# A change to a kernel

A Trainium2 kernel in Tile. Each change is traced through the code before it is run; then its result is given, and at the end why.

## The inputs

From the reference program:

~~~python
D_MODEL = 1024
BATCH = 1
SEQ = 512
DEPTH = 1
DEC_BATCH = 8
DEC_SEQ = 4
PAST_LEN = 2048
PAGE_SIZE = 128
D_MIX = D_MODEL
D_A = D_MIX // 2
CHUNK = 128
GM_GROUPS = 4
GM_GROUP_DIM = D_A // GM_GROUPS
D_B = D_MIX - D_A
HEAD_DIM = 64
N_HEADS = D_B // HEAD_DIM
N_KV_HEADS = 2
KV_REP = N_HEADS // N_KV_HEADS
KV_W = N_KV_HEADS * HEAD_DIM
IDX_HEADS = 8
IDX_DIM = 64
TOPK_MAX = 256
Q_BLOCK = 128
PROJ_SIZES = (D_A, D_A, N_HEADS * HEAD_DIM, KV_W, KV_W, IDX_HEADS * IDX_DIM, IDX_DIM, IDX_HEADS)
P_IN = sum(PROJ_SIZES)
N_MEM = 256
MEM_HEADS = 4
MEM_HEAD_DIM = 128
D_MEM = MEM_HEADS * MEM_HEAD_DIM
PK_HEADS = 8
N_KEYS = 128
N_EXPERTS = N_KEYS * N_KEYS
KEY_DIM = 128
KEY_HALF = KEY_DIM // 2
PK_TOPK = 16
PEER_BLOCK = 128
EPS = 1e-6
kernel_name = 'hybrid_gmlp_dsa_peer_decode_step'
~~~

The reference program's inputs, by name, type and shape:

~~~text
x_prompt: float32 [1, 512, 1024]
x_sample: float32 [8, 4, 1024]
cache_k: float32 [1, 160, 128, 2, 64]
cache_v: float32 [1, 160, 128, 2, 64]
cache_kidx: float32 [1, 160, 128, 64]
cache_mem_k: float32 [1, 8, 256, 4, 128]
cache_mem_v: float32 [1, 8, 256, 4, 128]
page_table: int32 [8, 16]
mem_prompt: float32 [1, 256, 1024]
norm_mix_g: float32 [1, 1024]
w_in: float32 [1, 1024, 2376]
gm_ln_g: float32 [1, 512]
gm_ln_b: float32 [1, 512]
gm_ws: float32 [1, 4, 128, 128]
gm_bs: float32 [1, 4, 128]
w_out: float32 [1, 1024, 1024]
norm_mem_g: float32 [1, 1024]
mem_norm_g: float32 [1, 1024]
mem_wq: float32 [1, 1024, 512]
mem_wkv: float32 [1, 1024, 1024]
mem_wo: float32 [1, 512, 1024]
norm_ffn_g: float32 [1, 1024]
peer_wq: float32 [1, 1024, 1024]
peer_keys: float32 [1, 8, 2, 128, 64]
peer_u: float32 [1, 16384, 1024]
peer_v: float32 [1, 16384, 1024]
final_norm_g: float32 [1024]
~~~

## The kernel

This version passes the check below. Parts that the changes do not touch are left out, as marked.

~~~python
from contextlib import ExitStack
import concourse.bass as bass
import concourse.tile as tile
from concourse import mybir
F32 = mybir.dt.float32
F32R = mybir.dt.float32r
F16 = mybir.dt.float16
BF16 = mybir.dt.bfloat16
I32 = mybir.dt.int32
U32 = mybir.dt.uint32
AF = mybir.ActivationFunctionType
ALU = mybir.AluOpType
AX = mybir.AxisListType
PSUM = bass.MemoryType.PSUM
DRAM = bass.MemoryType.DRAM
P = 128
NP = 512
NS = 32
NT = NP + NS
KT = 8
NB = 3
ND = NB * P
EPS = 1e-6
NEG = -1.0e30
GONE = -3.0e38
M_QI, M_KIW, M_Q, M_K, M_V, M_VA, M_UA = 0, 4, 5, 9, 10, 11, 15
class Room:
    def __init__(self, ap):
        self.ap, self.at, self.slots = ap, 0, {}
    def tile(self, shape, dtype, name, tag, bufs=1):
# ... lines 31 to 42 left out
class Kernel:
    def __init__(self, ctx, tc, I, O):
        self.ctx, self.tc, self.nc, self.I, self.O = ctx, tc, tc.nc, I, O
        self.gp, self.raws = None, -1
        self.n, self.s_routed, self.s_added = 0, False, False
        self.sides, self.chosen, self.pin, self.pin_v, self.pin_r = [], {}, None, None, None
        n, rest = P - self.AHEAD, P - self.KEEP
        self.LATE = [self.KEEP + p for p in range(rest) if (p + 1) * n // rest > p * n // rest]
        self.EARLY = [i for i in range(self.KEEP, P) if i not in self.LATE] + list(range(self.KEEP))
        self.consts()
    def pool(self, name, bufs=1, space=None, stack=None, right=False):
        kw = {"side": "right"} if right else {}
        if space is not None:
            kw["space"] = space
        return (stack or self.ctx).enter_context(self.tc.tile_pool(name=name, bufs=bufs, **kw))
    def t(self, pool, shape, dtype=F32, tag=None, bufs=None):
        self.n += 1
        kw = {} if bufs is None else {"bufs": bufs}
        return pool.tile(shape, dtype, name=f"t{self.n}", tag=tag or f"u{self.n}", **kw)
# ... lines 62 to 64 left out
        self.ones = self.t(c, [P, P])
        nc.vector.memset(self.ones, 1.0)
        self.ident = self.t(c, [P, P])
# ... lines 68 to 81 left out
        self.fold = self.t(c, [P, NS])
# ... lines 83 to 88 left out
    def banks(self, stack, name, **tags):
        self.ps, self.psa = self.pool(name, space=PSUM, stack=stack), tags
    def pst(self, tag):
        if tag not in self.psa:
            tag = "pb" if "pb" in self.psa else "pa"
        return self.t(self.ps, [P, 512], F32, tag=tag, bufs=self.psa[tag])
    def rstd(self, pool, ss, n, w, rows=P):
# ... lines 96 to 107 left out
        nc.vector.tensor_tensor(o, r, q, ALU.mult)
        return o
    def squares(self, room, x, kt, st, w, bufs=2):
        sq = self.t(room, [P, w], tag=f"nsq{w if w <= NS else 's'}", bufs=bufs)
        self.nc.scalar.square(sq, x)
        for b in range(0, w, P):
            m = min(P, w - b)
            self.nc.tensor.matmul(st[:m, b // P : b // P + 1], sq[:, b : b + m], self.ones[:, :1],
                                  start=kt == 0 and b == 0, stop=kt == KT - 1, skip_group_check=True)
    def row_factors(self, pool, st, w, rb):
        nc = self.nc
        nb = (w + P - 1) // P
        if w > NS:
            self.tick(self.NORM)
        ss = self.t(pool, [P, nb], tag=f"nss{nb}", bufs=2)
        if w % P:
            nc.vector.memset(ss, 1.0)
            if w > P:
                nc.vector.tensor_copy(ss[:, : nb - 1], st[:, : nb - 1])
            nc.vector.tensor_copy(ss[: w % P, nb - 1 : nb], st[: w % P, nb - 1 : nb])
        else:
            nc.vector.tensor_copy(ss, st[:, :nb])
        r = self.rstd(pool, ss, KT * P, nb)
        done = 0
        while done < w:
            n = min(512, w - done)
            bc = self.pst("pc")
            for o in range(0, n, P):
                m = min(P, n - o)
                dg = self.t(pool, [P, P], tag="ndg", bufs=2 if w > NS else 1)
                b = (done + o) // P
                nc.vector.tensor_scalar(dg, self.ident, r[:, b : b + 1], None, ALU.mult)
                nc.tensor.matmul(bc[:, o : o + m], self.ones, dg[:, :m], start=True, stop=True)
            nc.vector.tensor_copy(rb[:, done : done + n], bc[:, :n])
            done += n
    def scaled(self, hi, lo, x, g):
        self.nc.scalar.activation(hi, x, AF.Copy, scale=g)
        self.nc.vector.scalar_tensor_tensor(lo, x, g, hi, ALU.mult, ALU.subtract)
    def folded(self, pool, src, gain, w, parts, rb, room=None):
        nc = self.nc
        st = self.pst("pc")
        for kt in range(KT):
            x = self.t(pool, [P, w], tag="fx", bufs=4 if w > NP else 2)
            nc.sync.dma_start(x, src[:, kt, :])
            g = gain[:, kt : kt + 1]
            for hi, lo, cs in parts:
                self.scaled(hi[:, kt, :], lo[:, kt, :], x[:, cs], g)
            self.squares(room or pool, x, kt, st, w, 1 if room else 2)
        self.row_factors(pool, st, w, rb)
    def split(self, hi, lo, x):
        self.nc.scalar.copy(hi, x)
        with ExitStack() as st:
            if self.pin_r is not None:
                st.enter_context(self.tc.issue_after(getattr(self.pin_r, "ins", self.pin_r)))
            self.pin_v = self.nc.vector.tensor_tensor(lo, x, hi, ALU.subtract)
    def wtile(self, pool, src, kt=KT, n=P):
        more = pool is self.pw and self.gp is not None and self.RX
        if more:
            self.raws = (self.raws + 1) % (2 + self.RX)
        raw = self.t(self.gp, [P, kt, n], tag="wraw", bufs=self.RX) if more and self.raws > 1 else self.t(pool, [P, kt, n], tag="wraw", bufs=2)
        self.nc.sync.dma_start(raw, src)
        hi = self.t(pool, [P, kt, n], F32R, tag="whi", bufs=2)
        lo = self.t(pool, [P, kt, n], F32R, tag="wlo", bufs=2)
        self.split(hi, lo, raw)
        return hi, lo
    def project(self, pool, w, tiles, parts, emit, kts=KT):
        for m in tiles:
            wh, wl = self.wtile(pool, w[m], kt=kts)
            for xh, xl, cs in parts:
                n = cs.stop - cs.start
                ps = self.pst("pa")
                for kt in range(kts):
                    self.mm3(ps[:, :n], wh[:, kt, :], wl[:, kt, :], xh[:, kt, :], xl[:, kt, :], kt == 0, kt == kts - 1)
                    if kt % self.TK == self.TK - 1:
                        self.tick(n * 3 * self.TK * 0.43e-3)
                emit(m, cs, ps[:, :n])
    def mm3(self, out, ah, al, bh, bl, first, last):
        mm = self.nc.tensor.matmul
        mm(out, ah, bh, start=first, stop=False)
        mm(out, ah, bl, start=False, stop=False)
        self.pin = mm(out, al, bh, start=False, stop=last)
    def step_side(self, side):
        raw = lambda x: x.ins if hasattr(x, "ins") else x
        with ExitStack() as st:
            if self.PIN & 1 and side[3] is not None:
                st.enter_context(self.tc.issue_after(raw(self.pin)))
            if side[3] is not None and (side[3] or self.PIN & 2):
                st.enter_context(self.tc.issue_after(raw(self.pin_v)))
            pv = self.pin_v
            d = next(side[0], None)
            self.pin_v = pv
        return d
    def tick(self, us):
        for side in list(self.sides):
            side[1] += us
            while side[2] < side[1]:
                d = self.step_side(side)
                if d is None:
                    self.sides.remove(side)
                    break
                side[2] += d
    def merged(self, *gens):
        left = [[0.0, n, iter(g)] for n, g in enumerate(gens)]
        while left:
            x = min(left)
            d = next(x[2], None)
            if d is None:
                left.remove(x)
            else:
                x[0] += d
                yield d
    def start_side(self, gen, vector=False):
        self.sides.append([gen, 0.0, 0.0, vector])
        return self.sides[-1]
    def drain_side(self, side):
        if side in self.sides:
            while self.step_side(side) is not None:
                pass
            self.sides.remove(side)
    def build(self):
        nc, I, O = self.nc, self.I, self.O
# ... lines 229 to 239 left out
        self.pw = self.pool("weights")
        dram = self.pool("scratch", space=DRAM)
        self.pq = dram.tile([4, P, 8, P], F32, name="pq")
        self.wd = dram.tile([4 * NB - 1, P, P, 32], F32, name="wd")
        self.gd = dram.tile([self.AHEAD - self.KEEP, P, ND], F32, name="gd")
        self.x2 = dram.tile([P, KT, ND], F32, name="x2")
# ... lines 246 to 264 left out
    def choose(self, pool, b, last=None):
        q = self.t(pool, [P, 8, P], tag="rq", bufs=1)
        self.nc.scalar.dma_start(q, self.pq[b])
        i, j, g = yield from self.retrieve(pool, 8, lambda S: self.key_scores(S, q), 2 if b else 1, last)
        if b:
            self.chosen[b] = i, j, g
        else:
            self.places(pool, i, j, g, self.g_ix, self.g_g)
            self.step = self.GA
            self.gath = self.start_side(self.gathers(), self.GV)
    GA = 3.0
    ORDER = "1010101R111"
    RV = True
    KEEP, MORE = 44, 19
    XB, PB, RX = 3, 3, 1
    S_AT = 0
    def phase_a(self):
        nc, I, O = self.nc, self.I, self.O
        xs = ExitStack()
        samp = ExitStack()
        s1 = self.pool("s_idx", stack=samp, right=True)
        s2 = self.pool("s_kv", stack=samp, right=True)
        self.pages(s1, s2)
        pw = self.pw
        keep, head = ExitStack(), ExitStack()
        pm = self.pool("pa_mem", stack=xs)
# ... lines 291 to 293 left out
        qiT = self.t(pm, [P, 4, NT])
# ... lines 295 to 299 left out
        rb = self.t(pk, [P, NT])
# ... lines 301 to 303 left out
        room = Room(self.t(pq, [P, 1920]))
        kiT = self.t(pa, [P, NT])
        kT = self.t(pa, [P, NT])
        v_n = self.t(pa, [P, 4, P])
# ... lines 308 to 317 left out
        def proj(m, n, out, after=None):
            def emit(mm, cs, ps):
                o = out(mm - m)[:, cs]
                nc.vector.tensor_tensor(o, ps, rb[:, cs], ALU.mult)
                if after is not None:
                    nc.scalar.activation(o, o, after)
            self.project(pw, I["wA"], range(m, m + n), parts, emit)
# ... lines 325 to 419 left out
    def half(self, k, pw, h, uT, qT):
        nc, I = self.nc, self.I
        hh, hl = h
        w = 2 * P + k * NS
        c0 = k * 2 * P
        cols = slice(c0, c0 + w)
        pr = slice(c0, c0 + 2 * P)
        loc = slice(0, 2 * P)
        part = [(hh, hl, cols)]
        for n in range(4):
            self.split(hh[:, n, :], hl[:, n, :], uT[:, n, cols])
            self.split(hh[:, 4 + n, loc], hl[:, 4 + n, loc], qT[:, n, pr])
        if k:
            for n in range(4):
                self.split(hh[:, 4 + n, 2 * P :], hl[:, 4 + n, 2 * P :], self.s_y[:, n, :])
        xT, pm = yield
        nc.sync.dma_start(xT, I["xT"][:, :, cols])
        tmp = self.t(pm, [P, 6 * w])
        room = Room(tmp)
        rb = self.t(room, [P, w], tag="nrb")
        def residual(m, cs, ps):
            nc.vector.tensor_tensor(xT[:, m, :], xT[:, m, :], ps, ALU.add)
            self.squares(room, xT[:, m, :], m, st, w)
        def norm(n, hh=hh, hl=hl):
            for kt in range(KT):
                self.scaled(hh[:, kt, :], hl[:, kt, :], xT[:, kt, :], self.gains[:, n, kt : kt + 1])
            self.row_factors(pm, st, w, rb)
        st = self.pst("pc")
        self.project(pw, I["wO"], range(8), part, residual)
        yield
        norm(1)
# ... lines 451 to 455 left out
        if k:
            sample = self.samples_memory(self.pool("s_mem", stack=mst, right=True), qm[:, :, 2 * P :])
            next(sample)
        self.project(pw, I["wMQ"], range(4), part, lambda m, cs, ps: nc.vector.tensor_tensor(qm[:, m, :], ps, rb, ALU.mult))
        sides = [self.start_side(self.memory_rows(pm, qm, self.mk, pT, Room(tmp)))]
        if k:
            sides.append(self.start_side(sample))
        yield
        while any(r in self.sides for r in sides):
# ... lines 465 to 470 left out
        mst.close()
        pm = yield
        if not k:
            tmp = self.t(pm, [P, 6 * w])
        room = Room(tmp)
        rb = self.t(room, [P, w], tag="nrb")
        st = self.pst("pc")
        self.project(pw, I["wMO"], range(8), part, residual, kts=4)
        yield
        if k:
            nc.scalar.dma_start(self.x2[:, :, P:], xT[:, :, loc])
            nc.vector.tensor_copy(self.s_x, xT[:, :, 2 * P :])
        else:
            nc.scalar.dma_start(self.x2[:, :, :P], xT[:, :, P:])
            for kt in range(KT):
                self.natural(self.g_acc[:, kt, :], xT[:, kt, :P])
            norm(2)
        if k:
            pf = self.pool("pa_fold", stack=mst)
            fold = [self.t(pf, [P, KT, w], F32R) for _ in range(2)]
            part = [(*fold, cols)]
            norm(2, *fold)
        for kt in range(KT):
            y = self.t(room, [P, w], tag="ny", bufs=2)
            nc.vector.scalar_tensor_tensor(y, xT[:, kt, :], self.gains[:, 2, kt : kt + 1], rb, ALU.mult, ALU.mult)
            if k:
                self.split(hh[:, kt, :], hl[:, kt, :], y)
                h4 = self.t(pm, [P, 4, NS], tag="h4", bufs=1)
                nc.scalar.copy(h4, y[:, 2 * P :].unsqueeze(1).to_broadcast([P, 4, NS]))
                self.natural(self.s_h[:, kt, :], h4.rearrange("p s t -> p (s t)"))
# ... lines 501 to 506 left out
        def query(m, cs, ps):
            q = self.t(late, [P, w], tag="pq", bufs=2)
            nc.vector.tensor_tensor(q, ps, rb, ALU.mult)
            nc.scalar.dma_start(self.pq[2 * k : 2 * k + 2, :, m, :].rearrange("b p t -> p b t"), q[:, loc].rearrange("p (b t) -> p b t", b=2))
            if k:
                nc.vector.tensor_copy(self.s_qp[:, m, :], q[:, 2 * P :])
        self.project(pw, I["wP"], range(8), part, query)
        mst.close()
    def next_up(self, pool, cur, up, flip, w):
# ... lines 516 to 530 left out
        nc.vector.tensor_tensor(r, r, hi.bitcast(F32), ALU.mult)
        return r
    def masks(self, pool, room, qiT, kiT, wi_n, mb):
        nc = self.nc
        scs = []
        for b in range(1, 4):
            L = (b + 1) * P
            ts = slice(b * P, b * P + P)
            sc = self.t(room, [P, L], tag=f"msc{b}")
            scs.append(sc)
            for h in range(8):
                o = (h % 2) * 64
                ps = self.pst("pb")
                nc.tensor.matmul(ps[:, :L], qiT[o : o + 64, h // 2, ts], kiT[o : o + 64, :L], start=True, stop=True)
                r = self.t(room, [P, 512], tag="mrl")[:, :L]
                nc.scalar.activation(r, ps[:, :L], AF.Relu)
                if h == 0:
                    nc.vector.tensor_scalar(sc, r, wi_n[:, b, :1], None, ALU.mult)
                else:
                    nc.vector.scalar_tensor_tensor(sc, r, wi_n[:, b, h : h + 1], sc, ALU.mult, ALU.add)
                yield self.MASK * L * 1.2e-3
            nc.vector.tensor_tensor(sc[:, L - P :], sc[:, L - P :], self.cm, ALU.add)
        return scs
    def all_masks(self, pool, room, qiT, kiT, wi_n, mb):
        scs = yield from self.masks(pool, room, qiT, kiT, wi_n, mb)
        yield from self.merged(self.mask_best(pool, scs[0], mb[1]), self.mask_search(pool, room, scs[1:], mb[2:]))
    def mask_best(self, pool, sc, m):
        nc = self.nc
        src = sc
        for k in range(16):
            m8 = self.t(pool, [P, 8], tag="m8", bufs=4)
            nc.vector.max(m8, src)
            nc.vector.match_replace(m, m8, src, imm_value=GONE)
            src = m
            yield self.MB
        nc.vector.tensor_tensor(m, m, sc, ALU.not_equal)
        nc.vector.tensor_scalar(m, m, -1.0, -NEG, ALU.add, ALU.mult)
        self.masked = max(self.masked, 1)
    MB = 0.0
    def mask_search(self, pool, room, scs, mb):
# ... lines 571 to 601 left out
        V = self.next_up(pool, cur, inc, flip, 2)
        eqs = self.t(pool, [P, 2])
        for b in range(2):
            L = (b + 3) * P
# ... lines 606 to 617 left out
    MC, MD = 0.0, 0.0
    MKF, VS, VM = 0, False, None
    MASK = 0.5
    MRL = 1
    GATE = 0
    TK = 8
    ATT = 3.0
    MATT = 5.0
    NORM = 12.0
    def natural(self, out, x):
        ps = self.pst("pb")
        self.nc.tensor.transpose(ps[:, :P], x, self.ident)
        self.nc.scalar.copy(out, ps[:, :P])
    def memory_kv(self, pw, h, rb, room):
        nc, I, O, mk, mv = self.nc, self.I, self.O, self.mk, self.mv
        with ExitStack() as st:
            pk = self.pool("memkv", stack=st)
            self.folded(pk, I["memT"], self.gains[:, 3, :], 256, [(*h, slice(0, 256))], rb, room)
            def emit(m, cs, ps):
                if m < 4:
                    nc.vector.tensor_tensor(mk[:, m, :], ps, rb, ALU.mult)
                    return
                v = self.t(room, [P, 256], tag="nsqs", bufs=1)
                nc.vector.tensor_tensor(v, ps, rb, ALU.mult)
                pt = self.pst("pb")
                for b in range(2):
                    nc.tensor.transpose(pt[:, b * P : b * P + P], v[:, b * P : b * P + P], self.ident)
                nc.scalar.copy(mv[:, :, (m - 4) * P : (m - 3) * P], pt[:, :256].rearrange("p (b d) -> p b d", b=2))
            self.project(pw, I["wKV"], range(8), [(*h, slice(0, 256))], emit)
            nc.scalar.dma_start(O["memkT"], mk)
            nc.scalar.dma_start(O["memv"].rearrange("(b p) d -> p b d", p=P), mv)
    def memory_rows(self, pm, qm, mkT, pT, room):
        nc = self.nc
        c = 128.0 ** -0.5
# ... lines 652 to 675 left out
        nc, I, O = self.nc, self.I, self.O
# ... lines 677 to 720 left out
    def attend(self, pw, qT, kT, v_n, mb):
        nc = self.nc
        keep = {}
        def scores(b, r):
            L = (b + 1) * P
            pss = [self.pst("pa") for g in range(2)]
            for g, ps in enumerate(pss):
                o = g * 64
                nc.tensor.matmul(ps[:, :L], qT[o : o + 64, r, b * P : b * P + P], kT[o : o + 64, :L], start=True, stop=True)
            return [soft(b, ps[:, :L]) for ps in pss]
        def soft(b, ps):
            sm = self.t(pw, [P, 512], tag="sm", bufs=2 * self.SKEW + 2)[:, : (b + 1) * P]
            mx = self.t(pw, [P, 1], tag="mx", bufs=4)
            nc.vector.tensor_tensor_reduce(sm, ps, mb[b], 0.125, NEG, ALU.add, ALU.max, mx)
            nm = self.t(pw, [P, 1], tag="nm", bufs=4)
            nc.vector.tensor_scalar(nm, mx, -1.0, None, ALU.mult)
            z = self.t(pw, [P, 1], tag="z", bufs=4)
            nc.scalar.activation(sm, sm, AF.Exp, bias=nm, accum_out=z)
            rz = self.t(pw, [P, 1], tag="rz", bufs=4)
            nc.vector.reciprocal(rz, z)
            nc.scalar.activation(sm, sm, AF.Copy, scale=rz)
            return sm
        def values(b, r, g, sm):
            L = (b + 1) * P
            if r == 0 and g == 0:
                keep["y"] = self.pst("pc")
            if r % 2 == 0:
                keep[g] = self.t(pw, [P, 4, 2, P], tag=f"pts{g}", bufs=self.PTB)
            yb, pts = keep["y"], keep[g]
            pt = self.pst("pb")
            for s in range(b + 1):
                nc.tensor.transpose(pt[:, s * P : s * P + P], sm[:, s * P : s * P + P], self.ident)
            nc.scalar.copy(pts[:, : b + 1, r % 2, :], pt[:, :L].rearrange("p (s t) -> p s t", t=P))
            if r % 2:
                for s in range(b + 1):
                    nc.tensor.matmul(yb[g * 64 : g * 64 + 64, (r - 1) * P : (r + 1) * P], v_n[:, s, g * 64 : g * 64 + 64],
                                     pts[:, s, :, :], start=s == 0, stop=s == b)
            if r == 3 and g == 1:
                nc.scalar.copy(qT[:, :, b * P : b * P + P], yb.rearrange("p (r t) -> p r t", r=4))
                self.attended = b + 1
        ahead = []
        for b in range(4):
            while b > self.masked:
                yield 1.0
            for r in range(4):
                ahead.append([(b, r, g, sm) for g, sm in enumerate(scores(b, r))])
                if len(ahead) > self.SKEW:
                    for x in ahead.pop(0):
                        values(*x)
                yield self.ATT * (b + 1) / 2
        for pair in ahead:
            for x in pair:
                values(*x)
            yield self.ATT * 2
    SKEW = 1
    PTB = 1
    def routed(self, ins):
        if self.RPIN:
            self.rq.append(ins)
            if len(self.rq) > self.RLAG:
                self.pin_r = self.rq.pop(0)
    RPIN, RLAG = 0, 1
    def top16(self, pool, rows, n, work):
        nc = self.nc
        for lo in range(0, len(rows), 4):
            part = rows[lo : lo + 4]
            for src, v, x in part:
                nc.vector.max(v[:, :8], src)
            ws = []
            for src, v, x in part:
                w = self.t(pool, [P, n], tag=work, bufs=4)
                nc.vector.match_replace(w, v[:, :8], src, imm_value=GONE)
                ws.append(w)
            for (src, v, x), w in zip(part, ws):
                nc.vector.max(v[:, 8:], w)
            for src, v, x in part:
                self.routed(nc.vector.max_index(x[:, :8], v[:, :8], src))
            yield 2.0
            for (src, v, x), w in zip(part, ws):
                self.routed(nc.vector.max_index(x[:, 8:], v[:, 8:], w))
            yield 1.5
    def key_scores(self, S, q):
        nc = self.nc
        for x in range(2):
            for c in range(2):
                ps = self.pst("pb")
                o = c * 64
                for i in range(4):
                    h = 4 * x + i
                    nc.tensor.matmul(ps[:, i * P : i * P + P], q[o : o + 64, h, :], self.keys[o : o + 64, h, :],
                                     start=True, stop=True)
                nc.scalar.copy(S[:, c, 4 * x : 4 * x + 4, :], ps.rearrange("p (i n) -> p i n", i=4))
    def key_scores_s(self, S, q):
        nc = self.nc
        for c in range(2):
            ps = self.pst("pb")
            o = c * 64
            for i in range(2):
                for s in range(4):
                    nc.tensor.matmul(ps[s * NS : s * NS + NS, i * P : i * P + P], q[o : o + 64, 2 * s + i, :], self.keys[o : o + 64, 2 * s + i, :],
                                     start=True, stop=True)
            nc.scalar.copy(S[:, c, :, :], ps[:, : 2 * P].rearrange("p (i n) -> p i n", i=2))
    def retrieve(self, pool, H, scores, two=2, last=None):
        nc = self.nc
        W = 16 * H
        S = self.t(pool, [P, 2, H, P], tag="rS", bufs=1)
        scores(S)
        sv = self.t(pool, [P, 2, H, 16], tag="rsv", bufs=two)
        si = self.t(pool, [P, 2, H, 16], U32, tag="rsi", bufs=1)
# ... lines 830 to 854 left out
        s2 = self.t(pool, [P, W], U32, tag="rs2", bufs=1)
# ... lines 856 to 859 left out
        pf = self.t(pool, [P, W], tag="rpf", bufs=1)
# ... lines 861 to 890 left out
        pt = self.pst("pb")
# ... lines 892 to 934 left out
    def scores(self, i, between=None):
        nc, up = self.nc, self.up
        uh, ul = self.wtile(self.uw, self.I["uT"][i])
        ps = self.pst("pa")[:, :ND]
        for kt in range(KT):
            self.mm3(ps, uh[:, kt, :], ul[:, kt, :], self.hh[:, kt, :ND], self.hl[:, kt, :ND], kt == 0, kt == KT - 1)
            if between is not None and kt % self.FINE == self.FINE - 1:
                between((kt + 1.0) / KT)
        G = self.kept[i] if i in self.kept else self.t(up, [P, ND], tag="G", bufs=2)
        nc.scalar.activation(G, ps, AF.Gelu_apprx_tanh)
        return G
    AHEAD = 100
    G_STEP = 2.9
    GV = 1
    GW, GK, GL = 3.4, 3.0, 3.0
    WB, GB = 2, 3
    LAG = 3
    PIN = 2
    TILE = 3.9
    FINE = 2
    SO = 2
    OLA = 2
    R_COST = 300.0
    def experts(self):
        nc, I = self.nc, self.I
        ust, kst, cst = ExitStack(), ExitStack(), ExitStack()
        self.wb = self.t(self.pool("gates", stack=ust, right=True), [P, P, 32])
        self.kept, more = {}, []
        def keep(n, name):
            pk = self.pool(name, stack=kst, right=True)
            for _ in range(n):
                i = len(self.kept)
                self.kept[i] = self.t(pk, [P, ND])
        keep(self.KEEP - self.MORE, "kept")
        with ExitStack() as st:
# ... lines 970 to 973 left out
            def choose(b):
                yield from self.choose(pc, b, pr)
                if b == 3:
                    cst.close()
                    keep(self.MORE, "kept_more")
            def routing():
                yield from choose(1)
                for b in range(1, 4):
                    yield from self.merged(self.spread(pr, b - 1, *self.chosen[b]), choose(b + 1) if b < 3 else ())
# ... lines 983 to 986 left out
            for n, i in enumerate(self.EARLY):
                def between(part):
                    nonlocal spent
                    while spent < (n + part) * self.R_COST / self.AHEAD and (c := next(todo, None)) is not None:
                        spent += c
                    self.tick(self.TILE * self.FINE / KT)
                while i < self.KEEP and i not in self.kept:
                    spent += next(todo)
                G = self.scores(i, between)
# ... lines 996 to 1038 left out
    def tile_out(self, vp, i, acc, first, last):
        nc, I = self.nc, self.I
# ... lines 1041 to 1043 left out
        if i in self.kept:
            G = self.kept[i]
        elif i in self.EARLY:
            G = self.t(self.up, [P, ND], tag="Gin", bufs=self.GB)
            nc.sync.dma_start(G, self.gd[self.EARLY.index(i)])
        else:
            G = self.scores(i)
# ... lines 1051 to 1058 left out
        for b in range(NB):
            c = slice(b * P, b * P + P)
            for h in range(2):
                d = slice(h * 512, h * 512 + 512)
                self.mm3(acc[b][h], ph[:, c], pl[:, c], vh[:, d], vl[:, d], first, last)
    def finish(self, pf, gain, src, t0):
        nc = self.nc
        n = len(src)
# ... lines 1067 to 1072 left out
        nc.vector.tensor_tensor(s, ss[:, :, 0], ss[:, :, 1], ALU.add)
        r = self.rstd(pf, s, KT * P, n)
        for b in range(n):
            y = self.t(pf, [P, 2, 512], tag="fy", bufs=4)
            for h in range(2):
                nc.vector.scalar_tensor_tensor(y[:, h, :], src[b][h], r[:, b : b + 1], gain[:, h * 512 : h * 512 + 512], ALU.mult, ALU.mult)
            nc.sync.dma_start(self.O["y"][t0 + b * P : t0 + b * P + P, :], y.rearrange("p h d -> p (h d)"))
    COUNT = 1.2
    SA = 0.5
    def samples(self, s1, s2):
        yield from self.sample_scores(s1, s2)
        yield from self.sample_select(s1)
        self.selected = True
        while not self.keyed:
            yield 1.0
        yield from self.sample_attend(s2, s1)
    def fetch_kv(self, s2):
        n = len(self.kv)
        if n < 16:
            kv = self.t(s2, [P, 2048], tag="kv", bufs=self.RING)
            kv = kv.rearrange("p (m x) -> p m x", m=4)
            for m in range(4):
                self.gather(kv[:, m, :], self.I["cV" if n >= 8 else "cK"], self.s_ix[:, n * 4 + m : n * 4 + m + 1])
            self.kv.append(kv)
    RING = 3
    HOLD = 10
    IDX, SY, SZ = 1.0, 6.0, 8.0
    TK = 8
    def gather(self, out, src, ix):
        self.nc.gpsimd.indirect_dma_start(out=out, out_offset=None, in_=src, in_offset=bass.IndirectOffsetOnAxis(ap=ix, axis=0))
    def pages(self, s1, s2):
        nc, I = self.nc, self.I
        pid = self.t(s1, [P, 2])
        for x, n in enumerate((64, 32)):
            for r in range(0, P, n):
                nc.gpsimd.iota(pid[r : r + n, x : x + 1], [[0, 1]], base=0, channel_multiplier=1, allow_small_or_imprecise_dtypes=True)
        pt_i = self.t(s1, [P, P], I32, tag="pt", bufs=1)
        nc.gpsimd.dma_start(pt_i, I["page_table"].rearrange("b n -> (b n)").partition_broadcast(P))
        pf = self.t(s1, [P, P])
        nc.vector.tensor_copy(pf, pt_i)
        ix, self.s_ix = self.t(s1, [P, 64], I32), self.t(s1, [P, 64], I32)
        tmp = self.t(s1, [P, P], tag="pt", bufs=1)
        for c in range(2):
            r = slice(c * 64, c * 64 + 64)
            nc.vector.tensor_scalar(tmp[r, :64], pf[r].rearrange("p (n c) -> p n c", c=2)[:, :, c], 64.0, pid[r, :1], ALU.mult, ALU.add)
        nc.vector.tensor_copy(ix, tmp[:, :64])
        for u in range(4):
            r = slice(u * 32, u * 32 + 32)
            nc.vector.tensor_scalar(tmp[r, 64:96].rearrange("p (b k) -> p b k", k=4), pf[r].rearrange("p (b u k) -> p u b k", u=4, k=4)[:, u],
                                    32.0, pid[r, 1:], ALU.mult, ALU.add)
            nc.vector.tensor_scalar(tmp[r, 96:], pf[r].rearrange("p (n u) -> p u n", u=4)[:, u], 32.0, pid[r, 1:], ALU.mult, ALU.add)
        nc.vector.tensor_copy(self.s_ix, tmp[:, 64:])
        self.kv, self.rows, self.indexed, self.keyed = [], [], False, False
        for b in range(8):
            if b % 2 == 0:
                kx = self.t(s1, [P, 4, 512], tag="S8", bufs=2) if b < 4 else self.t(s2, [P, 2048], tag="kv", bufs=self.RING).rearrange("p (b x) -> p b x", b=4)
            self.rows.append(kx[:, b % 2 * 2 : b % 2 * 2 + 2, :].rearrange("p b (m x) -> p (b m) x", x=P))
            for m in range(8):
                self.gather(self.rows[b][:, m, :], I["cI"], ix[:, b * 8 + m : b * 8 + m + 1])
        for _ in range(self.RING - 2):
            self.fetch_kv(s2)
    def sample_scores(self, s1, s2):
        nc, I = self.nc, self.I
# ... lines 1136 to 1138 left out
        for c in range(2):
            src = slice(c * 64, c * 64 + 64)
            stage = self.t(s1, [P, 8, 4, 4], tag="qst", bufs=2)
            nc.vector.tensor_copy(stage[src].rearrange("p b m t -> p m b t"), qv[src])
# ... lines 1143 to 1151 left out
        ps = self.pst("pb")
# ... lines 1153 to 1170 left out
        ps = self.pst("pb")
# ... lines 1172 to 1191 left out
        ps = self.pst("pb")
# ... lines 1193 to 1195 left out
        ps = self.pst("pb")
# ... lines 1197 to 1208 left out
        one = self.ones[:, :1].to_broadcast([P, 17 * NS])
# ... lines 1210 to 1227 left out
        nc.vector.tensor_scalar(gt, sR, thr.bitcast(F32), None, ALU.is_gt, ALU.add, accum_out=cnt[:, :1])
# ... lines 1229 to 1251 left out
    def sample_keys(self, s1, s2):
# ... lines 1253 to 1255 left out
        for g in range(2):
            r = slice(g * 64, g * 64 + 64)
            for q in range(4):
                nc.vector.tensor_scalar(qb[r, :, g, q], self.s_q[r, q].rearrange("p (b t) -> p b t", t=4), 0.125, None, ALU.mult)
        qs = self.t(s2, [P, 4, 8, 16])
        self.s_room = Room(qs.rearrange("p e b q -> p (e b q)"))
        ps = self.pst("pb")
        for e in range(4):
            perm = self.t(s1, [P, P], tag="qst", bufs=2)
            nc.vector.tensor_copy(perm.rearrange("p (u g d) -> p u g d", u=4, g=2),
                                  self.ident.rearrange("p (g e d) -> p e g d", g=2, e=4)[:, e].unsqueeze(1).to_broadcast([P, 4, 2, 16]))
            nc.tensor.matmul(ps[:, e * P : e * P + P], perm, self.s_q.rearrange("p r t -> p (r t)"), start=True, stop=True)
        for e in range(4):
            nc.scalar.activation(qs[:, e].rearrange("p b (r t) -> p r b t", r=4), ps[:, e * P : e * P + P].rearrange("p (r b t) -> p r b t", r=4, b=8),
                                 AF.Copy, scale=0.125)
        own = self.t(s2, [P, 8])
        nc.vector.tensor_reduce(own, self.ident.rearrange("p (c d) -> p c d", d=16), AX.X, ALU.add)
        yield 1.0
        while not self.indexed:
            yield 1.0
        S = [self.t(s1, [P, 4, 512], tag="S8", bufs=2) for _ in range(2)]
        self.s_S = [S[b // 4][:, b % 4, :] for b in range(8)]
        for b in range(8):
            q4 = self.t(s2, [P, 4, P], tag="q4", bufs=1)
            nc.vector.tensor_tensor(q4.rearrange("p e (c q) -> p e c q", c=8), qs[:, :, b].unsqueeze(2).to_broadcast([P, 4, 8, 16]),
                                    own.unsqueeze(1).unsqueeze(3).to_broadcast([P, 4, 8, 16]), ALU.mult)
            ps = self.pst("pb")
            for k in range(4):
                o = ps.rearrange("p (m u x) -> p u m x", m=4, u=4)[:, k]
                for e in range(4):
                    nc.tensor.matmul(o, q4[:, e], self.kv[b][:, k, e * P : e * P + P].rearrange("p (m x) -> p m x", m=4),
                                     start=e == 0, stop=e == 3)
            nc.scalar.copy(self.s_S[b], ps)
            self.fetch_kv(s2)
            yield 4.0 * self.SK
        self.keyed = True
    SK = 1.0
    def sample_attend(self, s2, s1):
        nc, I = self.nc, self.I
# ... lines 1295 to 1299 left out
        def soft(S, x, m, z):
            nm = self.t(s2, [P, 1], tag="nm", bufs=4)
            nc.vector.tensor_scalar(nm, m, -1.0, None, ALU.mult)
            nc.scalar.activation(S, x, AF.Exp, bias=nm, accum_out=z)
        to_b = self.t(s2, [P, 2, 4, 8, 4], BF16)
        of = self.identb.rearrange("p (b t c) -> p b c t", t=4, c=4)
        for h in range(2):
            nc.vector.tensor_copy(to_b[:, h], of[:, 4 * h : 4 * h + 4, 0, :].unsqueeze(2).to_broadcast([P, 4, 8, 4]))
        def front(b):
            ps = self.pst("pb")
            to_c = self.t(s2, [P, 4, 8, 4], BF16, tag="toc", bufs=2)
            nc.vector.tensor_copy(to_c, of[:, b].unsqueeze(2).to_broadcast([P, 4, 8, 4]))
            nc.tensor.matmul(ps, to_c.rearrange("p c x t -> p (c x t)"), sel[:, : 16 * NS], start=True, stop=True)
            S = self.s_S[b]
            nc.vector.tensor_tensor_reduce(S, ps, S, 1.0, 2 * NEG, ALU.add, ALU.max, mz[:, 0, b : b + 1])
            soft(S, S, mz[:, 0, b : b + 1], mz[:, 1, b : b + 1])
            return S
        def turn(S):
            A = self.t(s1, [P, 4, 4, NS], tag="A", bufs=3)
            ps = self.pst("pb")
            for m in range(4):
                nc.tensor.transpose(ps[:, m * P : m * P + P], S[:, m * P : m * P + P], self.ident)
            nc.scalar.copy(A.rearrange("p m c q -> p (m c q)"), ps)
            return A
        def values(b, A):
            po = self.pst("pb")
            for m in range(4):
                for c in range(4):
                    nc.tensor.matmul(po[c * NS : c * NS + NS, :P], A[:, m, c, :], self.kv[8 + b][:, c, m * P : m * P + P],
                                     start=m == 0, stop=m == 3)
            nc.scalar.copy(part(b), po[:, :P])
            self.fetch_kv(s2)
        ps = self.pst("pb")
# ... lines 1333 to 1343 left out
        ps = self.pst("pb")
# ... lines 1345 to 1348 left out
        A = turn(nxt)
        partn = self.t(s1, [P, 2, P], tag="qst", bufs=2)
        for b in range(8):
# ... lines 1352 to 1360 left out
            if b < 7:
                A = turn(nxt)
# ... lines 1363 to 1365 left out
        X = self.t(s2, [P, 4, 20])
# ... lines 1367 to 1371 left out
        ps = self.pst("pb")
        nc.tensor.matmul(ps[:, :80], fold4, X.rearrange("p c x -> p (c x)"), start=True, stop=True)
        R = self.t(s2, [P, 5, 2, 8])
# ... lines 1375 to 1377 left out
        M = self.t(s2, [P, 8])
# ... lines 1379 to 1384 left out
        Z = self.t(s2, [P, 8])
# ... lines 1386 to 1410 left out
    def samples_memory(self, sm, qm):
        nc, I = self.nc, self.I
        def alone(x, b, n):
            o = self.t(sm, [P, n, NS], tag=f"al{n}", bufs=2)
            nc.gpsimd.memset(o, 0.0)
            nc.vector.tensor_copy(o[:, :, b * 4 : b * 4 + 4], x[:, :, b * 4 : b * 4 + 4])
            return o
        def fetch(n):
            if n < 16:
                own = n % ring < self.SMB
                t = self.t(sm, [P, 1024], tag="smkv", bufs=self.SMB) if own else self.t(self.gp, [P, 1024], tag="grow", bufs=self.LAG + 1)
                if n < 8:
                    nc.sync.dma_start(t.rearrange("p (h m) -> p h m", h=4), I["cMK"][n])
                else:
                    nc.sync.dma_start(t.rearrange("p (j d) -> p j d", j=2), I["cMV"][n - 8].rearrange("(j p) d -> p j d", p=P))
                mem.append(t)
# ... lines 1427 to 1431 left out
        ps = self.pst("pa")
# ... lines 1433 to 1441 left out
        A = self.t(sm, [P, 256])
# ... lines 1443 to 1448 left out
        ps = self.pst("pb")
# ... lines 1450 to 1464 left out
        ps = self.pst("pb")
        nc.tensor.transpose(ps[:, :P], oN, self.ident)
        self.split(self.hh[:, :4, ND:], self.hl[:, :4, ND:], ps[:, :P].rearrange("p (h t) -> p h t", h=4))
    SM = 1.5
    SMB = 2
    def gathers(self):
        nc, I, pool = self.nc, self.I, self.gp
        flat = lambda t: t.rearrange("p k d -> p (k d)")
        U, V = I["u"], I["v"].rearrange("i j k d -> (i j) (k d)")
# ... lines 1474 to 1502 left out
    def sample_route(self):
        with ExitStack() as st:
            pr = self.pool("s_route", stack=st)
            i, j, g = yield from self.retrieve(pr, 2, lambda S: self.key_scores_s(S, self.s_qp))
            self.places(pr, i, j, g, self.s_ie, self.s_ge)
        self.s_routed = True
    def sample_end(self):
        nc, I = self.nc, self.I
        sx, x, acc = self.lp, self.s_x, self.s_acc
        ps = self.pst("pb")
        for kt in range(KT):
# ... lines 1514 to 1518 left out
        st = self.pst("pc")
        for kt in range(KT):
            self.squares(sx, x[:, kt, :], kt, st, NS)
        rb = self.t(sx, [P, NS])
        self.row_factors(sx, st, NS, rb)
        for kt in range(KT):
            nc.vector.scalar_tensor_tensor(y[:, kt, :], x[:, kt, :], gain[:, kt : kt + 1], rb, ALU.mult, ALU.mult)
        nc.sync.dma_start(self.O["ysT"], y)
    def places(self, pool, i, j, g, ix, gg):
        nc = self.nc
        e = self.t(pool, [P, i.shape[-1]])
        nc.vector.scalar_tensor_tensor(e, i, 128.0, j, ALU.mult, ALU.add)
        nc.vector.tensor_copy(ix, e)
        nc.vector.tensor_copy(gg, g)
def _layouts(i):
    import numpy as np
    A = np.ascontiguousarray
    i = {k: np.asarray(v) for k, v in i.items()}
    def gain(g):
        return g.reshape(KT, P).T
    def wtiles(w):
        k, n = w.shape
        return A(w.reshape(k // P, P, n // P, P).transpose(2, 1, 0, 3))
# ... lines 1542 to 1571 left out
_OUTS = {
# ... lines 1573 to 1575 left out
def _results(o):
    import numpy as np
    A = np.ascontiguousarray
    kv = lambda x, n: A(x.T).reshape(n)
# ... lines 1580 to 1593 left out
def kernel(**inputs):
# ... lines 1595 to 1599 left out
    arrays, I, O = {}, {}, {}
    for name, a in _layouts(inputs).items():
        arrays[f"in_{name}"] = a
        I[name] = nc.dram_tensor(f"in_{name}", a.shape, mybir.dt.from_np(a.dtype), kind="ExternalInput").ap()
    for name, shape in _OUTS.items():
        O[name] = nc.dram_tensor(f"out_{name}", shape, F32, kind="ExternalOutput").ap()
# ... lines 1606 to 1611 left out
~~~

## The check

Each version is built for the chip and then run in the instruction-level simulator with its race detector on. The run must end, and the outputs must be finite and agree with the reference within bounds. A version can fail by a data race, a semaphore race, a deadlock, NaN or inf, wrong values, a read of memory that it has not written, or a refusal by the build. The simulator fills memory that was never written with NaN and refuses most reads of bytes that still belong to an earlier tile. Tile gives a tile its slot at its first write; tiles of one tag take their slots in the order in which the code first writes them, while other ready work may be reordered; a deadlock over slots is found when the kernel is built.

## Change 1, to the kernel above

~~~diff
--- before.py
+++ after.py
@@ -539,16 +539,19 @@
             sc = self.t(room, [P, L], tag=f"msc{b}")
             scs.append(sc)
             for h in range(8):
-                o = (h % 2) * 64
-                ps = self.pst("pb")
-                nc.tensor.matmul(ps[:, :L], qiT[o : o + 64, h // 2, ts], kiT[o : o + 64, :L], start=True, stop=True)
+                if h % 2 == 0:
+                    pair = [self.pst("pb") for _ in range(2)]
+                    for o, ps in zip((0, 64), pair):
+                        nc.tensor.matmul(ps[:, :L], qiT[o : o + 64, h // 2, ts], kiT[o : o + 64, :L], start=True, stop=True)
+                ps = pair[h % 2]
                 r = self.t(room, [P, 512], tag="mrl")[:, :L]
                 nc.scalar.activation(r, ps[:, :L], AF.Relu)
                 if h == 0:
                     nc.vector.tensor_scalar(sc, r, wi_n[:, b, :1], None, ALU.mult)
                 else:
                     nc.vector.scalar_tensor_tensor(sc, r, wi_n[:, b, h : h + 1], sc, ALU.mult, ALU.add)
-                yield self.MASK * L * 1.2e-3
+                if h % 2:
+                    yield 2 * self.MASK * L * 1.2e-3
             nc.vector.tensor_tensor(sc[:, L - P :], sc[:, L - P :], self.cm, ALU.add)
         return scs
     def all_masks(self, pool, room, qiT, kiT, wi_n, mb):
@@ -740,22 +743,24 @@
             nc.vector.reciprocal(rz, z)
             nc.scalar.activation(sm, sm, AF.Copy, scale=rz)
             return sm
-        def values(b, r, g, sm):
+        def values(b, r, sms):
             L = (b + 1) * P
-            if r == 0 and g == 0:
+            if r == 0:
                 keep["y"] = self.pst("pc")
-            if r % 2 == 0:
-                keep[g] = self.t(pw, [P, 4, 2, P], tag=f"pts{g}", bufs=self.PTB)
-            yb, pts = keep["y"], keep[g]
-            pt = self.pst("pb")
-            for s in range(b + 1):
-                nc.tensor.transpose(pt[:, s * P : s * P + P], sm[:, s * P : s * P + P], self.ident)
-            nc.scalar.copy(pts[:, : b + 1, r % 2, :], pt[:, :L].rearrange("p (s t) -> p s t", t=P))
+            yb = keep["y"]
+            for g, sm in enumerate(sms):
+                if r % 2 == 0:
+                    keep[g] = self.t(pw, [P, 4, 2, P], tag=f"pts{g}", bufs=self.PTB)
+                pt = self.pst("pb")
+                for s in range(b + 1):
+                    nc.tensor.transpose(pt[:, s * P : s * P + P], sm[:, s * P : s * P + P], self.ident)
+                nc.scalar.copy(keep[g][:, : b + 1, r % 2, :], pt[:, :L].rearrange("p (s t) -> p s t", t=P))
             if r % 2:
                 for s in range(b + 1):
-                    nc.tensor.matmul(yb[g * 64 : g * 64 + 64, (r - 1) * P : (r + 1) * P], v_n[:, s, g * 64 : g * 64 + 64],
-                                     pts[:, s, :, :], start=s == 0, stop=s == b)
-            if r == 3 and g == 1:
+                    for g in range(2):
+                        nc.tensor.matmul(yb[g * 64 : g * 64 + 64, (r - 1) * P : (r + 1) * P], v_n[:, s, g * 64 : g * 64 + 64],
+                                         keep[g][:, s, :, :], start=s == 0, stop=s == b, skip_group_check=True)
+            if r == 3:
                 nc.scalar.copy(qT[:, :, b * P : b * P + P], yb.rearrange("p (r t) -> p r t", r=4))
                 self.attended = b + 1
         ahead = []
@@ -763,14 +768,12 @@
             while b > self.masked:
                 yield 1.0
             for r in range(4):
-                ahead.append([(b, r, g, sm) for g, sm in enumerate(scores(b, r))])
+                ahead.append((b, r, scores(b, r)))
                 if len(ahead) > self.SKEW:
-                    for x in ahead.pop(0):
-                        values(*x)
+                    values(*ahead.pop(0))
                 yield self.ATT * (b + 1) / 2
-        for pair in ahead:
-            for x in pair:
-                values(*x)
+        for x in ahead:
+            values(*x)
             yield self.ATT * 2
     SKEW = 1
     PTB = 1
@@ -802,13 +805,13 @@
     def key_scores(self, S, q):
         nc = self.nc
         for x in range(2):
-            for c in range(2):
-                ps = self.pst("pb")
-                o = c * 64
-                for i in range(4):
-                    h = 4 * x + i
+            pair = [self.pst("pb") for _ in range(2)]
+            for i in range(4):
+                h = 4 * x + i
+                for o, ps in zip((0, 64), pair):
                     nc.tensor.matmul(ps[:, i * P : i * P + P], q[o : o + 64, h, :], self.keys[o : o + 64, h, :],
                                      start=True, stop=True)
+            for c, ps in enumerate(pair):
                 nc.scalar.copy(S[:, c, 4 * x : 4 * x + 4, :], ps.rearrange("p (i n) -> p i n", i=4))
     def key_scores_s(self, S, q):
         nc = self.nc
@@ -1092,7 +1095,7 @@
             kv = self.t(s2, [P, 2048], tag="kv", bufs=self.RING)
             kv = kv.rearrange("p (m x) -> p m x", m=4)
             for m in range(4):
-                self.gather(kv[:, m, :], self.I["cV" if n >= 8 else "cK"], self.s_ix[:, n * 4 + m : n * 4 + m + 1])
+                self.gather(kv[:, m, :], self.I["cV" if n >= 8 else "cK"], self.s_ix[:, n % 8 * 4 + m : n % 8 * 4 + m + 1])
             self.kv.append(kv)
     RING = 3
     HOLD = 10
@@ -1110,7 +1113,7 @@
         nc.gpsimd.dma_start(pt_i, I["page_table"].rearrange("b n -> (b n)").partition_broadcast(P))
         pf = self.t(s1, [P, P])
         nc.vector.tensor_copy(pf, pt_i)
-        ix, self.s_ix = self.t(s1, [P, 64], I32), self.t(s1, [P, 64], I32)
+        ix, self.s_ix = self.t(s1, [P, 64], I32), self.t(s1, [P, 32], I32)
         tmp = self.t(s1, [P, P], tag="pt", bufs=1)
         for c in range(2):
             r = slice(c * 64, c * 64 + 64)
@@ -1118,10 +1121,8 @@
         nc.vector.tensor_copy(ix, tmp[:, :64])
         for u in range(4):
             r = slice(u * 32, u * 32 + 32)
-            nc.vector.tensor_scalar(tmp[r, 64:96].rearrange("p (b k) -> p b k", k=4), pf[r].rearrange("p (b u k) -> p u b k", u=4, k=4)[:, u],
-                                    32.0, pid[r, 1:], ALU.mult, ALU.add)
-            nc.vector.tensor_scalar(tmp[r, 96:], pf[r].rearrange("p (n u) -> p u n", u=4)[:, u], 32.0, pid[r, 1:], ALU.mult, ALU.add)
-        nc.vector.tensor_copy(self.s_ix, tmp[:, 64:])
+            nc.vector.tensor_scalar(tmp[r, 64:96], pf[r].rearrange("p (n u) -> p u n", u=4)[:, u], 32.0, pid[r, 1:], ALU.mult, ALU.add)
+        nc.vector.tensor_copy(self.s_ix, tmp[:, 64:96])
         self.kv, self.rows, self.indexed, self.keyed = [], [], False, False
         for b in range(8):
             if b % 2 == 0:
@@ -1268,23 +1269,25 @@
         for e in range(4):
             nc.scalar.activation(qs[:, e].rearrange("p b (r t) -> p r b t", r=4), ps[:, e * P : e * P + P].rearrange("p (r b t) -> p r b t", r=4, b=8),
                                  AF.Copy, scale=0.125)
-        own = self.t(s2, [P, 8])
-        nc.vector.tensor_reduce(own, self.ident.rearrange("p (c d) -> p c d", d=16), AX.X, ALU.add)
+        own = self.t(s2, [P, 2])
+        nc.vector.tensor_reduce(own, self.ident.rearrange("p (u g d) -> p g u d", g=2, d=16), AX.XY, ALU.add)
         yield 1.0
         while not self.indexed:
             yield 1.0
         S = [self.t(s1, [P, 4, 512], tag="S8", bufs=2) for _ in range(2)]
         self.s_S = [S[b // 4][:, b % 4, :] for b in range(8)]
         for b in range(8):
-            q4 = self.t(s2, [P, 4, P], tag="q4", bufs=1)
-            nc.vector.tensor_tensor(q4.rearrange("p e (c q) -> p e c q", c=8), qs[:, :, b].unsqueeze(2).to_broadcast([P, 4, 8, 16]),
-                                    own.unsqueeze(1).unsqueeze(3).to_broadcast([P, 4, 8, 16]), ALU.mult)
+            q4 = self.t(s2, [P, 4, NS], tag="q4", bufs=2)
+            nc.vector.tensor_tensor(q4.rearrange("p e (c q) -> p e c q", c=2), qs[:, :, b].unsqueeze(2).to_broadcast([P, 4, 2, 16]),
+                                    own.unsqueeze(1).unsqueeze(3).to_broadcast([P, 4, 2, 16]), ALU.mult)
             ps = self.pst("pb")
-            for k in range(4):
-                o = ps.rearrange("p (m u x) -> p u m x", m=4, u=4)[:, k]
-                for e in range(4):
-                    nc.tensor.matmul(o, q4[:, e], self.kv[b][:, k, e * P : e * P + P].rearrange("p (m x) -> p m x", m=4),
-                                     start=e == 0, stop=e == 3)
+            out = ps.rearrange("p (m u x) -> p u m x", m=4, u=4)
+            for e in range(4):
+                for u in range(4):
+                    r = slice(u * NS, u * NS + NS)
+                    for k in range(4):
+                        nc.tensor.matmul(out[k * NS : k * NS + NS, u], q4[r, e], self.kv[b][r, k, e * P : e * P + P].rearrange("p (m x) -> p m x", m=4),
+                                         start=e == 0, stop=e == 3, skip_group_check=True, tile_position=(u * NS, k * NS))
             nc.scalar.copy(self.s_S[b], ps)
             self.fetch_kv(s2)
             yield 4.0 * self.SK
~~~

### Trace

1. Hunks in the diff's order.
   - `masks`: two `pst("pb")` banks are taken on even h, with two matmuls at row offsets 0 and 64; the yield comes on odd h only, doubled.
   - `attend.values`: handles both g in one call. Transposes go through "pb"; the matmuls into `yb` ("pc") interleave g inside s, with `skip_group_check=True`.
   - The drain loops of `attend` pass tuples `(b, r, sms)`.
   - `key_scores`: a pair of "pb" banks, i outer and offset inner.
   - `fetch_kv`: index column `n % 8 * 4 + m`.
   - `pages`: `s_ix` is [P, 32]; a single index layout comes from `tmp[:, 64:96]`.
   - `sample_keys`: `own` [P, 2], `q4` [P, 4, 32] with bufs=2, and 64 matmuls of 32x32 tiles into one "pb" bank, ordered e, u, k.

2. `masks`. At h=0, `pair` gets two tiles: rows 0:64 write the first, rows 64:128 the second. `qiT[..., h // 2, ts]` uses 0 for h=0 and 1, and 3 for h=6 and 7. At h=1 `ps = pair[1]`, which was computed from offset 64 as before. `r` and `sc` are used as before. Four yields of 2x replace eight of 1x. Does this need two live "pb" slots? Not strictly: both first writes precede the first ACT read in the code's order, but that read depends only on its own matmul; the tag's bank count is given in lines left out, so no finding is made here. The two row tiles write different banks, so they do not collide.

3. `values`. At r=0, `keep["y"]` gets a bank; g=0 and g=1 each get `keep[g]` under tags `pts0` and `pts1`. At r=1, column r % 2 = 1 is filled and `keep[g][:, s]` is read for s in 0..b, all of it written by the copies at r=0 and r=1. Can the interleaved groups clear each other's written bits? g=0 writes partitions 0:64 and g=1 writes 64:128. The Trainium skill, page "PSUM — Partial Sum Buffer", says that a starting matmul clears the whole bank, but only on the quadrants it writes. These are quadrants 0-1 and 2-3, so neither group touches the other's bits. At r=3 the starts clear the bits of columns 0:256, but those sums are already complete and the data stays. Both g contract over all 128 rows, so there is one row tile. This interleave holds.

4. Drain loops. With SKEW=1, the second append makes the length 2, and `values(*ahead.pop(0))` unpacks (b, r, [sm0, sm1]). After the loops one tuple is left, b=3, r=3, and it runs the copy into `qT` under `if r == 3`. The order of uses of "sm" is unchanged.

5. `key_scores`. For x=0, i=0..3, offset 0 fills pair[0] and offset 64 fills pair[1], at columns i*128. Each matmul is a start and stop by itself, so a cleared bit loses nothing. The copies for c=0 and 1 read the right banks. "pb" depth is again unseen.

6. `fetch_kv` and `pages`. For n=15, m=3 the column is 7*4+3 = 31, inside 32. All 32 columns are written for each of the four 32-row blocks before `tensor_copy(self.s_ix, tmp[:, 64:96])`. Each instruction's operands start in one quadrant. For V the old column 32+j held page order (n u), and the new column j holds the same. For K the layout does change: block u, column b*4+k used to hold page b*16 + u*4 + k and now holds b*16 + k*4 + u. Whether K is still read consistently depends on the matmul.

7. `sample_keys`, layout. `perm` makes partitions (u, g, d). `own[p, g']` sums the identity over u and d, giving 1 where p's g equals g'. `q4[r, e]` is then 32 rows by 32 columns (g, q), every byte of it written by the tensor_tensor. Old output: partition block u, slot k held page u*4+k. New output: `out[k * NS : k * NS + NS, u]` takes page k*4+u into block k, slot u. Blocks and slots agree with the old ones, so the index change is compensated.

8. `sample_keys`, accumulation. Does each (k, u) group keep its four terms over e? All groups share the one bank of `ps`. `out[..., u]` picks columns m*128 + u*32 + x, and block k is exactly quadrant k. Trace quadrant 0 (k=0):
   - e=0, u=0: start; clears the bank's bits on quadrant 0, writes slot 0 and sets its bits.
   - e=0, u=1: start; clears the bits of the whole bank on quadrant 0, slot 0 included; writes slot 1.
   - e=0, u=2 and u=3: the same again. After u=3 only slot 3's bits are set.
   - e=1, u=0: `start=False`; slot 0's bits are clear, so it overwrites. The e=0 term is lost.
   - e=1, u=1 and u=2: overwrite likewise. u=3 adds.
   - e=2 and e=3: all four slots add.

   So slots 0, 1 and 2 hold the terms e=1..3, and only slot 3 holds all four. Quadrants k=1..3 go the same way. The PSUM page states that two open groups in one bank and quadrant cannot both start, and that no error is raised. `skip_group_check=True` leaves the group check out. The removed loop ran e innermost, finishing each k before the next start.

9. Consequence. `nc.scalar.copy(self.s_S[b], ps)` takes scores that lack 16 of 64 head dimensions for three quarters of the past positions, for every b. `front` adds them to the mask product and exponentiates. The values stay finite, and the sample outputs move well beyond rounding.

10. The same loop has a second hazard. u=0 and u=1 are different row tiles (`tile_position=(u * NS, k * NS)`) writing one bank and quadrant, four instructions apart. The PSUM page says such writes collide on the chip and must be synchronised by software. Whether the simulator's detector models concurrency between row tiles is not shown in the printed lines, so this is possible rather than certain.

11. Space: `q4` falls from 2048 to 1024 bytes over both buffers, `own` and `s_ix` shrink, and no other SBUF tile grows.

12. Weighing. The lost e=0 term follows from the written bits on every schedule; the row-tile conflict comes next if it is checked; the unseen "pb" depth is a small risk. The forecast is finite but wrong sample attention outputs.

Verdict before the run: it gives wrong values (chance of passing: 4 in 100).

### Result

The version failed with a data race.

~~~text
PsumBankConflict: PSUM bank conflict (core 0): PE WRITE(t401_2778) and the earlier PE WRITE(t401_2778) both use PSUM bank 7, partitions 0-31, and nothing orders them: the earlier instruction is PE instruction #1127 and engine PE is only synchronized with PE instructions through #1124. PSUM collision: two Tensor Engine matmuls from different row tiles (stationary operands at SBUF partitions 0 and 32, tiling mode 32x32) write the same PSUM bank quadrant (partitions 0-31 and 0-31) without ordering. The PE array runs different row tiles of one tiling mode concurrently; on trn2 this is NRT error 1004 (PSUM_COLLISION) at 4 or more fp32 columns per matmul and silently wrong sums at 1-2 columns.
Prior Instruction I-2779 :  PE Matmult wait:S[DVE_49]>=594 out=[dt.float32@t401_2778_set:[[512, 32], [128, 4], [1, 32]]] in=[dt.float32@t31_336_set:[[2048, 32], [1, 128]], dt.float32@t400_2776_set:[[128, 32], [1, 32]]] start_tensor_calc=True stop_tensor_calc=False tile_size=(32, 32) tile_position=(0, 0) 
Current Instruction I-2783 :  PE Matmult out=[dt.float32@t401_2778_set+32:[[512, 32], [128, 4], [1, 32]]] in=[dt.float32@t31_336_set+65536:[[2048, 32], [1, 128]], dt.float32@t400_2776_set+4096:[[128, 32], [1, 32]]] start_tensor_calc=True stop_tensor_calc=False tile_size=(32, 32) tile_position=(32, 0) 
~~~

## Trying a fix

Steps 8 and 10 of the trace hold. I-2779 is u=0, k=0 at tile_position (0, 0) and I-2783 is u=1, k=0 at (32, 0), both writing t401_2778 in bank 7, partitions 0-31. Each row tile needs its own bank, which also keeps the written bits of its four terms.

~~~diff
--- before.py
+++ after.py
@@ -1281,13 +1281,15 @@
             nc.vector.tensor_tensor(q4.rearrange("p e (c q) -> p e c q", c=2), qs[:, :, b].unsqueeze(2).to_broadcast([P, 4, 2, 16]),
                                     own.unsqueeze(1).unsqueeze(3).to_broadcast([P, 4, 2, 16]), ALU.mult)
-            ps = self.pst("pb")
-            out = ps.rearrange("p (m u x) -> p u m x", m=4, u=4)
-            for e in range(4):
-                for u in range(4):
-                    r = slice(u * NS, u * NS + NS)
+            out = self.s_S[b].rearrange("p (m u x) -> p u m x", m=4, u=4)
+            for v in range(0, 4, 2):
+                pair = [self.pst("pb") for _ in range(2)]
+                for e in range(4):
                     for k in range(4):
-                        nc.tensor.matmul(out[k * NS : k * NS + NS, u], q4[r, e], self.kv[b][r, k, e * P : e * P + P].rearrange("p (m x) -> p m x", m=4),
-                                         start=e == 0, stop=e == 3, skip_group_check=True, tile_position=(u * NS, k * NS))
-            nc.scalar.copy(self.s_S[b], ps)
+                        for u, ps in enumerate(pair, v):
+                            r = slice(u * NS, u * NS + NS)
+                            nc.tensor.matmul(ps[k * NS : k * NS + NS, :P], q4[r, e], self.kv[b][r, k, e * P : e * P + P],
+                                             start=e == 0, stop=e == 3, skip_group_check=True, tile_position=(u * NS, k * NS))
+                for u, ps in enumerate(pair, v):
+                    nc.scalar.copy(out[:, u], ps[:, :P].rearrange("p (m x) -> p m x", m=4))
             self.fetch_kv(s2)
             yield 4.0 * self.SK
~~~

Each "pb" tile now receives one row tile, and each quadrant of it holds one group over e, so neither the collision nor the cleared bits remain. A slot is reused only after its ScalarE copy. The four copies fill all 512 columns in the old (m, u, x) order. Two "pb" tiles are open together in the code's order, as in `masks`, though neither copy depends on the other tile's matmuls; the count in force here is unseen, a small risk, and the untested key layout is the main one. Chance of passing: 85 in 100.

The patched version passed the check.

The run passes, so the collision is gone and the "pb" count suffices. The patch cures the fault, and one group per bank and quadrant also ends the lost e=0 term of step 8. The try's "Each row tile needs its own bank" is stricter than the rule: the message forbids two row tiles only one bank and quadrant without ordering, and separate banks are one way to keep it. It ran only in the simulator, not on a chip. It gives up having all four row tiles open together: u=0 and 1 go first, then u=2 and 3. One copy per b becomes four.

## Why change 1 failed

Row tiles of one tiling mode run concurrently and may not write one PSUM bank and quadrant without ordering. The rule is in the PSUM skill page and in the message; queue order and disjoint columns do not satisfy it. The earlier kernel was protected because `q4[:, e]` contracted all 128 rows, one row tile. A chip would be harmed: each matmul writes 128 columns, above the 4 at which both sources give error 1004.

The trace in hindsight. Steps 10 and 12 weighed it wrongly. Step 10 found the exact pair, "u=0 and u=1 are different row tiles", and then put it behind "Whether the simulator's detector models concurrency between row tiles is not shown". The PSUM page calls these writes a collision, and the result shows that the detector reports them.

Step 12 therefore ranked the lost e=0 term first. In the code's order the u=1 write of e=0 precedes every e=1 matmul, so the conflict is met before a partial sum is overwritten.

Step 8's fault stands by the PSUM page, but no run showed it alone. The patched version does not have it: `ps[k * NS : k * NS + NS, :P]` holds a single group over e in each quadrant of a bank, so no other start clears its bits.

Step 7's finding that the regrouped K index is compensated is borne out by the pass, since the patch keeps that index and `own`.

To carry over. When a change splits a matmul's contraction into row tiles, list bank and quadrant for each `tile_position`; two row tiles of one tiling mode that write the same one without ordering are a conflict, even at disjoint columns, and queue order does not settle it.
